# Moving the latent value projections behind the score matmuls and reordering each trip of the attention pipeline

A Trainium2 kernel in raw Bass, reviewed for correctness before it was run.

## The reference

~~~python
import math
import jax, jax.numpy as jnp
from jax import lax
import numpy as np
D_MODEL = 1024
BATCH = 1
SEQ = 1024
DEPTH = 1
HEAD_DIM = 64
D_MIX = D_MODEL
N_HEADS_A = 8
N_HEADS_B = 8
WIDTH_A = N_HEADS_A * HEAD_DIM
WIDTH_B = N_HEADS_B * HEAD_DIM
ROT_DIM = HEAD_DIM // 4
ROPE_THETA = 500000.0
DILATED_PATTERNS = ((128, 1), (512, 4), (2048, 16))
WIN_BLOCK = 128
KV_LATENT = 128
IDX_HEADS = 4
IDX_DIM = 64
TOPK_MAX = 256
Q_BLOCK = 128
EPS = 1e-6
IN_SPLITS = (WIDTH_A, WIDTH_A, WIDTH_A, WIDTH_A,
             WIDTH_B, KV_LATENT, WIDTH_B,
             IDX_HEADS * IDX_DIM, IDX_DIM, IDX_HEADS)
D_IN = sum(IN_SPLITS)
kernel_name = "hybrid_dilated_window_dsa_parallel_heads"
def rmsnorm(x, g):
    xf = x.astype(jnp.float32)
    y = xf * lax.rsqrt(jnp.mean(xf * xf, axis=-1, keepdims=True) + EPS)
    return (y * g.astype(jnp.float32)).astype(x.dtype)
def rope_tables(positions):
    inv_freq = ROPE_THETA ** (-jnp.arange(0, ROT_DIM, 2, dtype=jnp.float32) / ROT_DIM)
    ang = positions.astype(jnp.float32)[..., None] * inv_freq
    return jnp.cos(ang), jnp.sin(ang)
def apply_rope(x, cos, sin):
    half = ROT_DIM // 2
    xr = x[..., :ROT_DIM].astype(jnp.float32)
    x1, x2 = xr[..., :half], xr[..., half:]
    rot = jnp.concatenate([x1 * cos - x2 * sin, x2 * cos + x1 * sin], axis=-1)
    return jnp.concatenate([rot.astype(x.dtype), x[..., ROT_DIM:]], axis=-1)
def split_columns(proj):
    offs = [int(v) for v in np.cumsum(IN_SPLITS)[:-1]]
    return jnp.split(proj, offs, axis=-1)
def dilated_window_pattern(q, k, v, dilation, steps):
    B, S, H, D = q.shape
    n = S // dilation
    nb = -(-n // WIN_BLOCK)
    npad = nb * WIN_BLOCK
    def to_sub(t):
        t = t.reshape(B, n, dilation, H, D)
        return jnp.pad(t, ((0, 0), (0, npad - n), (0, 0), (0, 0), (0, 0)))
    def band(t):
        tp = jnp.pad(t, ((0, 0), (WIN_BLOCK, 0), (0, 0), (0, 0), (0, 0)))
        tp = tp.reshape(B, nb + 1, WIN_BLOCK, dilation, H, D)
        return jnp.concatenate([tp[:, :-1], tp[:, 1:]], axis=2)
    qb = to_sub(q).reshape(B, nb, WIN_BLOCK, dilation, H, D)
    kb = band(to_sub(k))
    vb = band(to_sub(v))
    s = jnp.einsum('bnqrhd,bnkrhd->bnrhqk', qb, kb).astype(jnp.float32) * (D ** -0.5)
    qi = jnp.arange(WIN_BLOCK)[:, None]
    kj = jnp.arange(2 * WIN_BLOCK)[None, :]
    diff = qi + WIN_BLOCK - kj
    key_step = jnp.arange(nb)[:, None, None] * WIN_BLOCK - WIN_BLOCK + kj[None]
    mask = (diff >= 0) & (diff <= steps) & (key_step >= 0)
    s = jnp.where(mask[None, :, None, None], s, -jnp.inf)
    m = jnp.max(s, axis=-1, keepdims=True)
    p = jnp.exp(s - m)
    l = jnp.sum(p, axis=-1, keepdims=True)
    o = jnp.einsum('bnrhqk,bnkrhd->bnqrhd', (p / l).astype(v.dtype), vb)
    lse = (m + jnp.log(l))[..., 0]
    o = o.reshape(B, npad, dilation, H, D)[:, :n].reshape(B, S, H, D)
    lse = lse.transpose(0, 1, 4, 2, 3).reshape(B, npad, dilation, H)[:, :n].reshape(B, S, H)
    return o, lse
def dilated_mixture(q, k, v):
    outs, lses = [], []
    for window, dilation in DILATED_PATTERNS:
        o, lse = dilated_window_pattern(q, k, v, dilation, window // dilation)
        outs.append(o)
        lses.append(lse)
    alpha = jax.nn.softmax(jnp.stack(lses, axis=-1), axis=-1)
    o = jnp.stack(outs, axis=-1).astype(jnp.float32)
    return jnp.einsum('bshdp,bshp->bshd', o, alpha).astype(q.dtype)
def indexed_sparse_attention(q, k, latent, iq, ik, iw):
    B, S, HB, D = q.shape
    n_blocks = S // Q_BLOCK
    topk = min(TOPK_MAX, S // 4)
    b_idx = jnp.arange(B)[:, None, None]
    key_pos = jnp.arange(S)
    def to_blocks(t):
        return jnp.swapaxes(t.reshape((B, n_blocks, Q_BLOCK) + t.shape[2:]), 0, 1)
    def block_fn(args):
        qb, iqb, iwb, start = args
        t = start + jnp.arange(Q_BLOCK)
        sc_idx = jnp.einsum('bqhd,bsd->bqhs', iqb, ik).astype(jnp.float32)
        index_score = jnp.einsum('bqhs,bqh->bqs', jax.nn.relu(sc_idx), iwb.astype(jnp.float32))
        admissible = key_pos[None, None, :] <= t[None, :, None]
        index_score = jnp.where(admissible, index_score, -jnp.inf)
        _, sel = lax.top_k(index_score, topk)
        valid = sel <= t[None, :, None]
        k_sel = k[b_idx, sel]
        v_sel = latent[b_idx, sel]
        s = jnp.einsum('bqhd,bqkd->bqhk', qb, k_sel).astype(jnp.float32) * (D ** -0.5)
        s = jnp.where(valid[:, :, None, :], s, -jnp.inf)
        p = jax.nn.softmax(s, axis=-1).astype(v_sel.dtype)
        return jnp.einsum('bqhk,bqkc->bqhc', p, v_sel)
    starts = jnp.arange(n_blocks, dtype=jnp.int32) * Q_BLOCK
    out = lax.map(block_fn, (to_blocks(q), to_blocks(iq), to_blocks(iw), starts))
    return jnp.swapaxes(out, 0, 1).reshape(B, S, HB, latent.shape[-1])
def setup_inputs(seed: int = 0) -> dict:
    key = jax.random.key(seed)
    ks = jax.random.split(key, 12)
    x = jax.random.normal(ks[0], (BATCH, SEQ, D_MODEL), jnp.float32)
    start = jax.random.randint(ks[1], (BATCH, 1), 0, 4096, dtype=jnp.int32)
    positions = (start + jnp.arange(SEQ, dtype=jnp.int32)[None, :]).astype(jnp.int32)
    def gain(k, n):
        return 1.0 + 0.01 * jax.random.normal(k, (DEPTH, n), jnp.float32)
    return {
        "x": x,
        "positions": positions,
        "norm_in_gain": gain(ks[2], D_MODEL),
        "w_in": jax.random.normal(ks[3], (DEPTH, D_MODEL, D_IN), jnp.float32) * D_MODEL ** -0.5,
        "kv_norm_gain": gain(ks[4], KV_LATENT),
        "w_uk": jax.random.normal(ks[5], (DEPTH, KV_LATENT, HEAD_DIM), jnp.float32) * KV_LATENT ** -0.5,
        "w_uv": jax.random.normal(ks[6], (DEPTH, N_HEADS_B, KV_LATENT, HEAD_DIM), jnp.float32) * KV_LATENT ** -0.5,
        "idx_k_norm_gain": gain(ks[7], IDX_DIM),
        "branch_norm_gain_a": gain(ks[8], WIDTH_A),
        "branch_norm_gain_b": gain(ks[9], WIDTH_B),
        "w_out": jax.random.normal(ks[10], (DEPTH, D_MIX, D_MODEL), jnp.float32) * D_MIX ** -0.5,
        "final_norm_gain": 1.0 + 0.01 * jax.random.normal(ks[11], (D_MODEL,), jnp.float32),
    }
def reference(x, positions, norm_in_gain, w_in, kv_norm_gain, w_uk, w_uv, idx_k_norm_gain,
              branch_norm_gain_a, branch_norm_gain_b, w_out, final_norm_gain):
    B, S, _ = x.shape
    cos, sin = rope_tables(positions)
    cos_h, sin_h = cos[:, :, None, :], sin[:, :, None, :]
    h = x
    for layer in range(DEPTH):
        u = rmsnorm(h, norm_in_gain[layer])
        proj = u @ w_in[layer]
        qa, ka, va, za, qb, ckv, zb, iq, ik, iw = split_columns(proj)
        qa = apply_rope(qa.reshape(B, S, N_HEADS_A, HEAD_DIM), cos_h, sin_h)
        ka = apply_rope(ka.reshape(B, S, N_HEADS_A, HEAD_DIM), cos_h, sin_h)
        va = va.reshape(B, S, N_HEADS_A, HEAD_DIM)
        o_a = dilated_mixture(qa, ka, va).reshape(B, S, WIDTH_A)
        y_a = rmsnorm(o_a * jax.nn.silu(za), branch_norm_gain_a[layer])
        qb = apply_rope(qb.reshape(B, S, N_HEADS_B, HEAD_DIM), cos_h, sin_h)
        ckv = rmsnorm(ckv, kv_norm_gain[layer])
        kb = apply_rope(ckv @ w_uk[layer], cos, sin)
        iq = apply_rope(iq.reshape(B, S, IDX_HEADS, IDX_DIM), cos_h, sin_h)
        ik = apply_rope(rmsnorm(ik, idx_k_norm_gain[layer]), cos, sin)
        iw = iw * (IDX_HEADS ** -0.5 * IDX_DIM ** -0.5)
        o_lat = indexed_sparse_attention(qb, kb, ckv, iq, ik, iw)
        o_b = jnp.einsum('bshc,hcd->bshd', o_lat, w_uv[layer]).reshape(B, S, WIDTH_B)
        y_b = rmsnorm(o_b * jax.nn.silu(zb), branch_norm_gain_b[layer])
        h = h + jnp.concatenate([y_a, y_b], axis=-1) @ w_out[layer]
    return rmsnorm(h, final_norm_gain)
_drawn_inputs = setup_inputs
def setup_inputs(seed=0):
    import zlib
    import numpy as np
    out = dict(_drawn_inputs(seed))
    spreads = {}
    factors = {'kv_norm_gain': 19.118,
     'branch_norm_gain_a': 64.0,
     'branch_norm_gain_b': 64.0,
     'final_norm_gain': 31.992}
    for name, (base, spread) in spreads.items():
        noise = np.random.default_rng([zlib.crc32(name.encode()), seed]).standard_normal(out[name].shape)
        drawn = base * np.exp(spread * noise) if base else spread * noise
        out[name] = __import__('jax').numpy.asarray(drawn.astype(out[name].dtype))
    for name, factor in factors.items():
        out[name] = (out[name] * factor).astype(out[name].dtype)
    return out
~~~

## The kernel before

This version passed the check below.

Parts that the change does not touch are left out, as marked.

~~~python
import math
import numpy as np
import concourse.bass as bass
from concourse import mybir
from contextlib import ExitStack
F32 = mybir.dt.float32
F32R = mybir.dt.float32r
BF16 = mybir.dt.bfloat16
I32 = mybir.dt.int32
U8 = mybir.dt.uint8
ALU = mybir.AluOpType
ACT = mybir.ActivationFunctionType
P = 128
SEQ = 1024
D = 1024
HD = 64
HA = HB = 8
WIDTH = HA * HD
ROT, HALF = HD // 4, HD // 8
IH = 4
LAT = 128
TOPK = min(256, SEQ // 4)
EPS = 1e-6
THETA = 500000.0
PATTERNS = ((128, 1), (512, 4), (2048, 16))
SPLITS = (WIDTH, WIDTH, WIDTH, WIDTH, WIDTH, LAT, WIDTH, IH * HD, HD, IH)
OFF = [0]
# ... lines 28 to 30 left out
T = SEQ // P
KT = D // P
SCALE = HD ** -0.5
BIG = 1e30
FILL = -3e38
IDXW = IH * HD + HD + IH + LAT
CH_IDX, CH_QA, CH_KA, CH_VA, CH_QB, CH_ZA, CH_ZB, CH_OUT0, CH_OUT1 = range(9)
NIN = 7
CHUNK_COL = {CH_QA: QA0, CH_KA: KA0, CH_VA: VA0, CH_QB: QB0, CH_ZA: ZA0, CH_ZB: ZB0}
CHUNK_W = [IDXW] + [512] * 8
CI_IQ, CI_IK, CI_IW, CI_CKV = 0, IH * HD, IH * HD + HD, IH * HD + HD + IH
NSTAGE = 3
SPILL = 4
SEL = range(TOPK // P, T)
NSEL = len(SEL)
SOFF = {}
# ... lines 47 to 49 left out
    _o += (_t + 1) * P
STOT = _o
IDX_GROUPS = [(t, k0, min(512, (t + 1) * P - k0)) for t in SEL for k0 in range(0, (t + 1) * P, 512)]
TORD = (7, 0, 6, 1, 5, 2, 4, 3)
HEADS = HA + HB
UNITS = [(head, t) for head in range(HEADS) for t in TORD]
NU = len(UNITS)
TIE_PARTS = 6
TIE_AT = {3 + 5 * n // 3: n for n in range(TIE_PARTS * NSEL)}
LAG_T, LAG_V = 3, 4
SM_SLOTS, PT_SLOTS = 4, 3
PT_PARTS = [[(b, min(4, t + 1 - b)) for b in range(0, t + 1, 4)] for _, t in UNITS]
def prep_names(head):
    return [("q", head, g) for g in range(2)] + [("k", head, g) for g in range(2) if head < HA]
def side_uses(i):
    if i >= NU:
        return []
    head, j = divmod(i, T)
    names = []
    if head == 0 and j < 2:
        names.append(("kbt", j))
    if head + 1 < HEADS and 2 <= j < 2 + len(prep_names(head + 1)):
        names.append(prep_names(head + 1)[j - 2])
    if 1 <= i <= 3:
        names += [("vb", n) for n in range(3 * i - 3, min(3 * i, T))]
    if head >= HA and j == 6:
        names.append(("ya", head - HA))
    return names
IDX_STEPS = {(CH_QA, 1, 3): [("ckv", 0)], (CH_QA, 1, 4): [("ckv", 1)],
             (CH_QA, 1, 5): [("ik", 0), ("ik", 1)], (CH_QA, 1, 6): [("iq", SEL[0])]}
for _i, (_t, _k0, _w) in enumerate(IDX_GROUPS):
    for _h in range(IH):
        _at = (CH_QA * 4 + 1) * KT + 7 + (IH * _i + _h) // 2
        _names = IDX_STEPS.setdefault((_at // (4 * KT), _at // KT % 4, _at % KT), [])
        if _h == 0 and _k0 == 0 and _t + 1 in SEL:
            _names.append(("iq", _t + 1))
        _names.append(("score", _i, _h))
IDX_STEPS[CH_VA, 0, 3] = [("kb",)]
X_STEPS = {(p, k): 2 * p + 2 + n for p in range(T // 2 - 1) for n, k in enumerate((1, 4) if p else (3, 6))}
IDX_TILES = ((0, T - 4), (T - 4, T - 2), (T - 2, T))
def transpose_uses():
    uses = [(("rows",), "V")]
    for t in range(T):
        uses += [(("x", t, g), "V") for g in range(2)]
        if t == 1:
            uses.append((("gains",), "V"))
    for key in sorted(IDX_STEPS):
        uses += [(n, "A" if n[0] in ("ckv", "kb") else "V") for n in IDX_STEPS[key] if n[0] != "score"]
    uses += [(n, "V") for n in prep_names(0)]
    for i in range(NU + LAG_T):
        uses += [(n, "A" if n[0] == "vb" else "V") for n in side_uses(i)]
        if i >= LAG_T:
            u = i - LAG_T
            uses += [(("p", u, n), "A" if part == (0, 4) else "V") for n, part in enumerate(PT_PARTS[u])]
    uses += [(("yb", t), "V") for t in range(T)]
    return uses
USES = transpose_uses()
USE_AT = {name: n for n, (name, _) in enumerate(USES)}
def bank_ring():
    banks, before, last = [], [], {}
    first, end = USE_AT[("q", 0, 0)], USE_AT[("yb", 0)]
    for n in range(len(USES)):
        ring = (1, 6, 5) if first <= n < end else (1, 6)
        bank = ring[(n - first) % len(ring)]
        banks.append(bank)
        before.append(last.get(bank))
        last[bank] = n
    return banks, before
USE_BANK, USE_BEFORE = bank_ring()
def freed(n):
    return sum(e == "A" for _, e in USES[:n + 1]), sum(e == "V" for _, e in USES[:n + 1])
def rounded(n):
    return sum(e == "V" and name[0] not in ("p", "rows", "gains") for name, e in USES[:n + 1])
def hybrid_layer(nc, x, positions, norm_in_gain, w_in, kv_norm_gain, w_uk, w_uv, idx_k_norm_gain,
# ... lines 124 to 127 left out
    K = 1024
# ... lines 129 to 137 left out
    def sem(name):
        return ctx.enter_context(nc.semaphore(name))
    with ctx:
# ... lines 141 to 143 left out
        uk = sb("uk", [P, HD])
        uv = sb("uv", [P, HB, HD])
        g_kv = sb("g_kv", [P, LAT])
        g_ik = sb("g_ik", [P, HD])
# ... lines 148 to 158 left out
        iw = sb("iw", [P, T, IH])
        shift = sb("shift", [P, NU])
        denom = sb("denom", [P, HEADS, T])
        rden = sb("rden", [P, HEADS, T])
# ... lines 163 to 179 left out
        R = o + (32 + 2 * NSTAGE) * K
        uhi = at("uhi", [P, KT, SEQ], F32R, R)
        ulo = at("ulo", [P, KT, SEQ], F32R, R + 32 * K)
        vb = at("vb", [P, T, WIDTH], F32, R)
        khi = at("khi", [P, 2, SEQ], F32R, R + 16 * K)
        klo = at("klo", [P, 2, SEQ], F32R, R + 24 * K)
# ... lines 186 to 189 left out
        Q = R + 64 * K
# ... lines 191 to 194 left out
        S = Q + 32 * K
        score = at("score", [P, STOT], F32, S)
        ckvT = at("ckvT", [P, SEQ], F32, S + 17 * K)
        xsq = at("xsq", [P, 2, D], BF16, S + 17 * K)
        dist = at("dist", [P, SEQ], I32, S)
# ... lines 200 to 205 left out
        V = S + 21 * K
# ... lines 207 to 213 left out
        W = V + 24 * K
# ... lines 215 to 241 left out
        psum = ctx.enter_context(nc.psum_tensor("psum", [P, 8, 512], F32))
        PROJ_BANKS = ((0, 7), (4, 5))
        OBANK = (0, 7)
        OUT_BANKS = ((4, 5), (2, 3), (0, 7))
        q_dram = nc.dram_tensor("qb_spill", [T, P, WIDTH], F32, kind="Internal").ap()
        z_dram = [nc.dram_tensor(f"z{b}_spill", [T, P, WIDTH], F32, kind="Internal").ap() for b in range(2)]
# ... lines 248 to 260 left out
        s_rs = sem("x_rstd")
        s_tr = sem("transposed")
        s_hi = sem("rounded_part")
        s_fa = sem("freed_by_act")
# ... lines 265 to 286 left out
        s_kbr = sem("kb_roped")
        s_sc = sem("scores")
        s_mk = sem("masked")
        s_ex = sem("exps")
# ... lines 291 to 310 left out
        def w_landing(n):
# ... lines 312 to 315 left out
            return wraw[:, m % NSTAGE, :], s_w[m % NSTAGE], 16 * (m // NSTAGE + 1)
        def tbank(name, lanes=slice(0, P)):
            return psum[lanes, USE_BANK[USE_AT[name]], :]
        def mask_of(head, t):
# ... lines 320 to 330 left out
        def _(sp):
            def load_w(g):
# ... lines 333 to 337 left out
                if c == CH_IDX:
                    sp.dma_start(dst[:, 0:CI_CKV], w_in[0, rows, IQ0:D_IN]).then_inc(sw, 16)
                    sp.dma_start(dst[:, CI_CKV:IDXW], w_in[0, rows, CKV0:CKV0 + LAT]).then_inc(sw, 16)
                elif c < NIN:
                    sp.dma_start(dst, w_in[0, rows, CHUNK_COL[c]:CHUNK_COL[c] + 512]).then_inc(sw, 16)
                else:
# ... lines 344 to 359 left out
            sp.dma_start(uk[:, :], w_uk[0]).then_inc(s_small, 16)
            sp.dma_start(uv[:, :, :], w_uv[0].rearrange("h c d -> c h d")).then_inc(s_small, 16)
            def store_spill(c, t):
                n = (c - CH_QB) * T + t
# ... lines 364 to 379 left out
            for n in range(SPILL):
                sp.wait_ge(s_spill[n], 16 * 3 * T // SPILL)
            sp.wait_ge(s_tr, USE_AT[("k", HA - 1, 1)] + 1)
            sp.dma_start(qb[:, :, :], q_dram.rearrange("t p n -> p t n")).then_inc(s_qb, 16)
            def load_za(t):
# ... lines 385 to 401 left out
            sp.dma_start(fgain[:, :], final_norm_gain.unsqueeze(0).to_broadcast([P, D])).then_inc(s_gend, 16)
            sp.wait_ge(s_tr, USE_AT[("ya", T - 1)] + 1)
            sp.wait_ge(s_yss, T)
            for n in range(T // 2):
                load_residual(1, n)
            sp.wait_ge(s_mk, NU)
            for n in range(T // 2):
                load_residual(0, n)
# ... lines 410 to 418 left out
        def _(pool):
# ... lines 420 to 466 left out
            def double(head):
# ... lines 468 to 470 left out
                if head >= 2:
                    pool.wait_ge(s_tr, USE_AT[("k", head - 2, 1)] + 1)
                src = ka[:, :, head * HD:(head + 1) * HD].unsqueeze(2).to_broadcast([P, T, 2, HD])
                g.tensor_copy(kdup[:, head % 2] if head else kdup0[:, :, :, :], src).then_inc(s_kd, 1)
# ... lines 475 to 538 left out
        def _(act):
            a = nc.scalar
            def w_high(n):
# ... lines 542 to 547 left out
                if c == CH_OUT1:
                    act.wait_ge(s_pv, NU)
                elif c:
                    if k < KT - 1:
                        act.wait_ge(s_wused, (c - 1) * (KT - 1) + k + 1)
# ... lines 553 to 555 left out
            def part_high(name, dst):
                act.wait_ge(s_tr, USE_AT[name] + 1)
                a.activation(dst, tbank(name, slice(0, dst.shape[0])), ACT.Copy).then_inc(s_hi, 1)
            def bank_copy(name, dst):
                act.wait_ge(s_tr, USE_AT[name] + 1)
                a.activation(dst, tbank(name)[:, 0:dst.free_size()], ACT.Copy).then_inc(s_fa, 1)
            def squares(t):
                if t >= 2:
# ... lines 564 to 582 left out
            def evac(c, t):
                act.wait_ge(s_proj, c * T + t + 1)
                fn, n = ACT.Copy, (c - CH_QB) * T + t
                if c == CH_IDX:
                    act.wait_ge(s_rs, t + 1)
                    dst = proji[:, t, :]
                elif c in (CH_QA, CH_KA):
                    dst = (qa if c == CH_QA else ka)[:, t, :]
                elif c == CH_VA:
                    act.wait_ge(s_isum, IH * len(IDX_GROUPS))
                    dst = va[:, t, :]
# ... lines 594 to 599 left out
            def idx_step(name):
                if name[0] == "ckv":
                    bank_copy(name, ckvT[:, name[1] * 512:(name[1] + 1) * 512])
                elif name[0] == "kb":
                    act.wait_ge(s_tr, USE_AT[name] + 1)
                    src = tbank(name).rearrange("p (t d) -> p t d", d=HD).unsqueeze(2).to_broadcast([P, T, 2, HD])
                    a.activation(kb[:, :, :, :], src, ACT.Copy).then_inc(s_fa, 1)
                elif name[0] == "ik":
                    part_high(name, ikhi[:, name[1] * 512:(name[1] + 1) * 512])
                elif name[0] == "iq":
                    t = name[1]
                    if t - 2 in SEL:
                        last = max(i for i, grp in enumerate(IDX_GROUPS) if grp[0] == t - 2)
                        act.wait_ge(s_isc, IH * (last + 1))
                    part_high(name, iqst[0:HD, t % 2, :])
                else:
                    n, w = IH * name[1] + name[2], IDX_GROUPS[name[1]][2]
                    act.wait_ge(s_isc, n + 1)
                    if n >= 4:
                        act.wait_ge(s_isum, n - 3)
                    a.activation(relu[:, n % 4, 0:w], psum[:, 2 + n % 2, 0:w], ACT.Relu).then_inc(s_rel, 1)
            for c in range(NIN):
                for p in range(4):
                    for k in range(KT):
                        if k == (KT - 2 if p == 3 and c > CH_QA else KT - 1):
                            evac(c, 2 * p)
                            evac(c, 2 * p + 1)
                        if c == 0 and (p, k) in X_STEPS:
                            x_high(X_STEPS[p, k])
                            squares(X_STEPS[p, k])
                        if p == 3 and (c + 1) * KT + k < CH_OUT0 * KT + KT - 2:
                            w_high((c + 1) * KT + k)
                        for name in IDX_STEPS.get((c, p, k), ()):
                            idx_step(name)
            def side(name):
                kind, head = name[0], name[1]
                if kind == "vb":
                    bank_copy(name, vb[:, head, :])
                    return
                if kind == "kbt":
                    part_high(name, kbhi[:, head * 512:(head + 1) * 512])
                    return
                if kind == "ya":
                    part_high(name, yhi[0][:, :, head * P:(head + 1) * P])
                    return
                cols = slice(name[2] * 512, (name[2] + 1) * 512)
                if head >= 2:
                    act.wait_ge(s_sc, T * (head - 1))
                part_high(name, qst[0:HD, head % 2, cols] if kind == "q" else khi[:, head % 2, cols])
            def y_squares(b, t):
                n = b * T + t
                if b == 0:
                    act.wait_ge(s_ya, t + 1)
                if n >= 2:
                    act.wait_ge(s_yss, n - 1)
                a.activation(ysq[:, n % 2, :], (qa if b == 0 else qb)[:, t, :], ACT.Square,
                             accum_out=ms_y[:, n:n + 1]).then_inc(s_yss, 1)
            for name in prep_names(0):
                side(name)
            w_high(CH_OUT0 * KT + KT - 2)
            w_high(CH_OUT0 * KT + KT - 1)
            for i in range(NU + LAG_T):
                for name in side_uses(i):
                    side(name)
                if i >= LAG_T:
                    u = i - LAG_T
                    for n, (b, nb) in enumerate(PT_PARTS[u]):
                        if USES[USE_AT[("p", u, n)]][1] == "A":
                            if u >= PT_SLOTS:
                                act.wait_ge(s_pv, u - PT_SLOTS + 1)
                            bank_copy(("p", u, n), pt[:, u % PT_SLOTS, b * P:(b + nb) * P])
                if i < NU:
                    head, t = UNITS[i]
                    act.wait_ge(s_mk, i + 1)
                    v = sm[:, i % SM_SLOTS, 0:(t + 1) * P]
                    a.activation(v, v, ACT.Exp, bias=shift[:, i:i + 1], scale=-1.0,
                                 accum_out=denom[:, head, t:t + 1]).then_inc(s_ex, 1)
                    if head >= HA and i % T == T - 1:
                        y_squares(0, head - HA)
            def yb_high(t):
                part_high(("yb", t), yhi[1][:, :, t * P:(t + 1) * P])
            yb_high(0)
            yb_high(1)
            act.wait_ge(s_yb, HB)
            for t in range(T):
                if t >= 2:
                    yb_high(t)
                y_squares(1, t)
                w_high(CH_OUT1 * KT + t)
            for n in range(2 * T):
                c, t = divmod(n, T)
                act.wait_ge(s_h, n + 1)
                if n >= 2:
                    act.wait_ge(s_hs, n - 1)
                a.activation(ysq[:, n % 2, :], hres[c][:, t, :], ACT.Square, accum_out=ms_o[:, n:n + 1])\
                    .then_inc(s_hs, 1)
        @block.tensor
        def _(pe):
            te = nc.tensor
            def bank_free(name):
                before = USE_BEFORE[USE_AT[name]]
                if before is not None:
# ... lines 702 to 706 left out
            def turn(name, tiles):
                bank_free(name)
                b = tbank(name)
                for j, v in enumerate(tiles):
                    ins = te.matmul(b[0:v.shape[1], j * P:(j + 1) * P], v, ident[:, :], start=True, stop=True,
                                    is_transpose=True)
                ins.then_inc(s_tr, 1)
            def both(v):
                return v.rearrange("p a d -> p (a d)")
# ... lines 716 to 719 left out
            def gains_turn():
                pe.wait_ge(s_gains, 32)
                bank_free(("gains",))
                te.matmul(tbank(("gains",))[:, 0:KT], gyr[:, :], ident[0:T, 0:T], start=True, stop=True,
                          is_transpose=True).then_inc(s_tr, 1)
            def pair(c, p, src_ready):
                q = c * 4 + p
# ... lines 727 to 729 left out
                for k in range(KT):
                    if p == 0:
                        pe.wait_ge(s_wsplit, c * KT + k + 1)
                    for t in (2 * p, 2 * p + 1):
                        dst, cols = proj_bank(c, t), slice(t * P, (t + 1) * P)
                        if k == 0:
                            src_ready(t)
                        te.matmul(dst, uhi[:, k, cols], whi[:, k, 0:w], start=(k == 0), stop=False)
                        te.matmul(dst, uhi[:, k, cols], wlo[:, k, 0:w], start=False, stop=False)
                        ins = te.matmul(dst, ulo[:, k, cols], whi[:, k, 0:w], start=False, stop=(k == KT - 1))
                        if k == KT - 1:
                            ins.then_inc(s_proj, 1)
                        elif p == 3 and t == T - 1:
                            ins.then_inc(s_wused, 1)
                    if c == 0 and (p, k) in X_STEPS:
                        if (p, k) == min(X_STEPS):
                            gains_turn()
                        x_turn(X_STEPS[p, k])
                    for name in IDX_STEPS.get((c, p, k), ()):
                        idx_step(name)
            def idx_step(name):
                if name[0] == "ckv":
                    pe.wait_ge(s_ni, 4 * (name[1] + 1))
                    turn(name, [proji[:, 4 * name[1] + j, CI_CKV:IDXW] for j in range(4)])
                elif name[0] == "kb":
                    bank_free(name)
                    pe.wait_ge(s_fa, freed(USE_AT[("ckv", 1)])[0])
                    for t in range(T):
                        ins = te.matmul(tbank(name)[:, t * HD:(t + 1) * HD], ckvT[:, t * P:(t + 1) * P], uk[:, :],
                                        start=True, stop=True)
                    ins.then_inc(s_tr, 1)
                elif name[0] == "ik":
                    pe.wait_ge(s_ikd, 1)
                    turn(name, [both(ikdup[:, 4 * name[1] + j]) for j in range(4)])
                elif name[0] == "iq":
                    pe.wait_ge(s_roi, name[1] + 1)
                    turn(name, [proji[:, name[1], h * HD:(h + 1) * HD] for h in range(IH)])
                else:
                    _, i, h = name
                    t, k0, w = IDX_GROUPS[i]
                    n = IH * i + h
                    if k0 == 0 and h == 0:
                        pe.wait_ge(s_fv, freed(USE_AT[("iq", t)])[1])
                    if n >= 2:
                        pe.wait_ge(s_rel, n - 1)
                    dst, q = psum[:, 2 + n % 2, 0:w], iqst[:, t % 2, h * P:(h + 1) * P]
                    te.matmul(dst, q, ikhi[:, k0:k0 + w], start=True, stop=False)
                    te.matmul(dst, q, iklo[:, k0:k0 + w], start=False, stop=True).then_inc(s_isc, 1)
            pe.wait_ge(s_const, 3 + HALF + 3 + 1)
            pe.wait_ge(s_posf, 1)
            for n, v in enumerate((ginr, posf)):
                ins = te.matmul(tbank(("rows",))[:, n * T:(n + 1) * T], v[:, :], ident[0:T, 0:T], start=True,
                                stop=True, is_transpose=True)
            ins.then_inc(s_tr, 1)
            x_turn(0)
            x_turn(1)
            for c in range(NIN):
                for p in range(4):
                    pair(c, p, lambda t: pe.wait_ge(s_fv, freed(USE_AT[("x", t, 1)])[1]) if c == 0 else None)
            def side(name):
                kind, head = name[0], name[1]
                if kind == "vb":
                    bank_free(name)
                    te.matmul(tbank(name), ckvT[:, head * P:(head + 1) * P],
                              uv[:, :, :].rearrange("p h d -> p (h d)"), start=True, stop=True).then_inc(s_tr, 1)
                elif kind == "ya":
                    pe.wait_ge(s_ya, head + 1)
                    turn(name, [qa[:, head, j * P:(j + 1) * P] for j in range(4)])
                elif kind == "kbt":
                    pe.wait_ge(s_kbr, 4 * (head + 1))
                    turn(name, [both(kb[:, 4 * head + j]) for j in range(4)])
                else:
                    if head == HA and kind == "q":
                        pe.wait_ge(s_qb, 16)
                    if kind == "k":
                        pe.wait_ge(s_kd, head + 1)
                        twice = kdup[:, head % 2] if head else kdup0[:, :, :, :]
                        turn(name, [both(twice[:, 4 * name[2] + j]) for j in range(4)])
                        return
                    src = qa if head < HA else qb
                    cols = slice(head % HA * HD, (head % HA + 1) * HD)
                    turn(name, [src[:, 4 * name[2] + j, cols] for j in range(4)])
            def scores(i):
                head, t = UNITS[i]
                n = (t + 1) * P
                if i >= 2:
                    pe.wait_ge(s_mk, i - 1)
                if i % T == 0:
                    pe.wait_ge(s_fv, freed(USE_AT[prep_names(head)[-1]])[1])
# ... lines 819 to 821 left out
                for k0 in range(0, n, 512):
                    w = min(512, n - k0)
                    dst = psum[:, 2 + 2 * (i % 2) + k0 // 512, 0:w]
                    hi = (khi[:, head % 2, :] if head < HA else kbhi)[:, k0:k0 + w]
                    lo = (klo[:, head % 2, :] if head < HA else kblo)[:, k0:k0 + w]
                    te.matmul(dst, q, hi, start=True, stop=False)
                    ins = te.matmul(dst, q, lo, start=False, stop=True)
                ins.then_inc(s_sc, 1)
            def p_turn(u):
                pe.wait_ge(s_ex, u + 1)
                for n, (b, nb) in enumerate(PT_PARTS[u]):
                    turn(("p", u, n), [sm[:, u % SM_SLOTS, (b + j) * P:(b + j + 1) * P] for j in range(nb)])
            def values(u):
                head, t = UNITS[u]
                by_act, by_dve = freed(USE_AT[("p", u, len(PT_PARTS[u]) - 1)])
                pe.wait_ge(s_fa, by_act)
                pe.wait_ge(s_fv, by_dve)
                if u % T == 0 and head >= 2:
                    pe.wait_ge(s_on, head - 1)
                v = va if head < HA else vb
                cols = slice(head % HA * HD, (head % HA + 1) * HD)
                dst = psum[:, OBANK[head % 2], t * HD:(t + 1) * HD]
                for b in range(t + 1):
                    ins = te.matmul(dst, pt[:, u % PT_SLOTS, b * P:(b + 1) * P], v[:, b, cols],
                                    start=(b == 0), stop=(b == t))
                ins.then_inc(s_pv, 1)
            pe.wait_ge(s_rope, 2 * T)
            for n, name in enumerate(prep_names(0)):
                if n == 2:
                    pe.wait_ge(s_pev, NIN * T)
                side(name)
            for i in range(NU + LAG_V):
                for name in side_uses(i):
                    side(name)
                if LAG_T <= i < NU + LAG_T:
                    p_turn(i - LAG_T)
                if i < NU:
                    scores(i)
                if i >= LAG_V:
                    values(i - LAG_V)
            def yb_turn(t):
                if t == 0:
                    pe.wait_ge(s_yb, HB)
                turn(("yb", t), [qb[:, t, j * P:(j + 1) * P] for j in range(4)])
            def out_part(n, b):
                c, t = CH_OUT0 + n // T, n % T
                hi, lo = w_split(c)
                if b == 0 and n == 0:
                    pe.wait_ge(s_fv, freed(USE_AT[("ya", T - 1)])[1])
                if b == 0 and n == 2:
                    pe.wait_ge(s_on, HEADS)
                if b == 0 and n >= 3:
                    pe.wait_ge(s_h, n - 2)
                if b == 1 and c == CH_OUT0:
                    pe.wait_ge(s_fv, freed(USE_AT[("yb", t)])[1])
                dst, cols = psum[:, OUT_BANKS[n % 3][b], :], slice(t * P, (t + 1) * P)
                for j in range(KT // 2):
                    k = b * KT // 2 + j
                    if t == 0:
                        pe.wait_ge(s_wsplit, c * KT + k + 1)
                    te.matmul(dst, yhi[b][:, j, cols], hi[:, k, :], start=(j == 0), stop=False)
                    te.matmul(dst, yhi[b][:, j, cols], lo[:, k, :], start=False, stop=False)
                    ins = te.matmul(dst, ylo[b][:, j, cols], hi[:, k, :], start=False, stop=(j == KT // 2 - 1))
                if b == 1:
                    ins.then_inc(s_proj, 1)
# ... lines 887 to 902 left out
        def _(dve):
# ... lines 904 to 909 left out
            def part_low(name, dst, hi, lanes=slice(0, P)):
                dve.wait_ge(s_hi, rounded(USE_AT[name]))
                v.tensor_tensor(dst, tbank(name, lanes), hi.bitcast(F32), ALU.subtract).then_inc(s_fv, 1)
            dve.wait_ge(s_rows, 32)
            v.tensor_copy(posf[:, :], posr[:, :]).then_inc(s_posf, 1)
            dve.wait_ge(s_tr, USE_AT[("rows",)] + 1)
            v.tensor_copy(ginT[:, :], tbank(("rows",))[:, 0:T])
            v.tensor_copy(post[:, :], tbank(("rows",))[:, T:2 * T]).then_inc(s_fv, 1)
            def x_mean(t):
                dve.wait_ge(s_ss, t + 1)
# ... lines 920 to 925 left out
            def angles():
# ... lines 927 to 940 left out
                top = float(np.float32(3.1415925))
                step(v.tensor_scalar(ang[:, :, :], ang[:, :, :], top, -top, ALU.min, ALU.max))
                step(v.tensor_scalar(turns[:, :, :], ang[:, :, :], -1.0, None, ALU.mult))
                step(v.tensor_tensor(ang2[:, :, :], ang[:, :, :], turns[:, :, :], ALU.max))
# ... lines 945 to 965 left out
            u_low(1)
            dve.wait_ge(s_tr, USE_AT[("gains",)] + 1)
            v.tensor_copy(gyT[:, :], tbank(("gains",))[:, 0:KT]).then_inc(s_fv, 1)
            angles()
            x_mean(0)
# ... lines 971 to 1006 left out
            for key in sorted(IDX_STEPS):
                for name in IDX_STEPS[key]:
                    if name[0] == "ik":
                        cols = slice(name[1] * 512, (name[1] + 1) * 512)
                        part_low(name, iklo[:, cols], ikhi[:, cols])
                    elif name[0] == "iq":
                        q = iqst[:, name[1] % 2, :]
                        part_low(name, q[HD:P], q[0:HD], slice(0, HD))
                    elif name[0] == "score":
                        _, i, h = name
                        t, k0, w = IDX_GROUPS[i]
# ... lines 1018 to 1060 left out
            def tie_step(n):
# ... lines 1062 to 1064 left out
                if n == 0:
                    dve.wait_ge(s_wsplit, (NIN + 1) * KT)
                if part == -1:
                    step(v.tensor_scalar(rank[:, 0:w], s, candf(j), None, ALU.is_gt, ALU.add,
                                         accum_out=cnt[:, j:j + 1]))
                    step(v.tensor_scalar(need[:, j:j + 1], cnt[:, j:j + 1], -1.0, float(TOPK),
                                         ALU.mult, ALU.add))
                elif part == 0:
                    step(v.tensor_scalar(eq[:, 0:w], s, candf(j), None, ALU.is_equal))
                elif part == 1:
                    step(v.tensor_tensor_scan(rank[:, 0:w], eq[:, 0:w], eq[:, 0:w], 0.0, ALU.add, ALU.max))
                elif part == 2:
                    step(v.scalar_tensor_tensor(eq[:, 0:w], rank[:, 0:w], need[:, j:j + 1], eq[:, 0:w],
                                                ALU.is_le, ALU.mult))
                elif part == 3:
                    step(v.scalar_tensor_tensor(s, s, candf(j), eq[:, 0:w], ALU.is_gt, ALU.add))
                else:
                    step(v.tensor_scalar(s, s, BIG, -BIG, ALU.mult, ALU.add))
            def y_low(name, b, t):
                cols = slice(t * P, (t + 1) * P)
                part_low(name, ylo[b][:, :, cols], yhi[b][:, :, cols])
            def side(name):
                kind, head = name[0], name[1]
                if kind == "vb":
                    return
                if kind == "kbt":
                    cols = slice(head * 512, (head + 1) * 512)
                    part_low(name, kblo[:, cols], kbhi[:, cols])
                    return
                if kind == "ya":
                    y_low(name, 0, head)
                    return
                cols = slice(name[2] * 512, (name[2] + 1) * 512)
                if kind == "q":
                    q = qst[:, head % 2, cols]
                    part_low(name, q[HD:P], q[0:HD], slice(0, HD))
                else:
                    part_low(name, klo[:, head % 2, cols], khi[:, head % 2, cols])
            def mask(i):
                head, t = UNITS[i]
                n = (t + 1) * P
                dve.wait_ge(s_sc, i + 1)
                if i >= SM_SLOTS:
                    dve.wait_ge(s_tr, USE_AT[("p", i - SM_SLOTS, len(PT_PARTS[i - SM_SLOTS]) - 1)] + 1)
                b = 2 + 2 * (i % 2)
                src = psum[:, b:b + 2, :].rearrange("p a b -> p (a b)")[:, 0:n]
                v.tensor_tensor_reduce(out=sm[:, i % SM_SLOTS, 0:n], in0=src, in1=mask_of(head, t), scale=-SCALE,
                                       scalar=3e38, op0=ALU.add, op1=ALU.min,
                                       accum_out=shift[:, i:i + 1]).then_inc(s_mk, 1)
            def normalise(head):
                dve.wait_ge(s_pv, T * (head + 1))
                dve.wait_ge(s_ex, T * (head + 1))
                v.reciprocal(rden[:, head, :], denom[:, head, :]).then_inc(s_rd, 1)
                dve.wait_ge(s_rd, head + 1)
                dst = (qa if head < HA else qb)[:, :, head % HA * HD:(head % HA + 1) * HD]
                src = psum[:, OBANK[head % 2], :].rearrange("p (t d) -> p t d", d=HD)
                v.tensor_tensor(dst, src, rden[:, head, :].unsqueeze(2).to_broadcast([P, T, HD]), ALU.mult)\
                    .then_inc(s_on, 1)
                if head >= HA:
                    m = head - HA
                    dve.wait_ge(s_on, head + 1)
                    dve.wait_ge(s_zb[m % 2], 16 * (m // 2 + 1))
                    v.tensor_tensor(dst, dst, zb_in[:, m % 2, :, :], ALU.mult).then_inc(s_yb, 1)
            for name in prep_names(0):
                side(name)
            for i in range(NU + LAG_T):
                for name in side_uses(i):
                    side(name)
                if i >= LAG_T:
                    u = i - LAG_T
                    for n, (b, nb) in enumerate(PT_PARTS[u]):
                        name = ("p", u, n)
                        if USES[USE_AT[name]][1] == "V":
                            dve.wait_ge(s_tr, USE_AT[name] + 1)
                            if u >= PT_SLOTS:
                                dve.wait_ge(s_pv, u - PT_SLOTS + 1)
                            v.tensor_copy(pt[:, u % PT_SLOTS, b * P:(b + nb) * P], tbank(name)[:, 0:nb * P])\
                                .then_inc(s_fv, 1)
                if i < NU:
                    mask(i)
                if i in TIE_AT:
                    tie_step(TIE_AT[i])
                if i >= T + LAG_V and (i - LAG_V) % T == 0:
                    normalise((i - LAG_V) // T - 1)
            normalise(HEADS - 1)
            def residual(n):
                c, t = divmod(n, T)
                dve.wait_ge(s_proj, NIN * T + n + 1)
                if t % 2 == 0:
                    dve.wait_ge(s_xr[c][t // 2], 16)
                if c == 0:
                    dve.wait_ge(s_yr, t + 2)
                d = hres[c][:, t, :]
                part_a, part_b = (psum[:, bank, :] for bank in OUT_BANKS[n % 3])
                v.scalar_tensor_tensor(d, part_a, rs_y[:, t:t + 1], d, ALU.mult, ALU.add).then_inc(s_h0, 1)
                dve.wait_ge(s_h0, n + 1)
                v.scalar_tensor_tensor(d, part_b, rs_y[:, T + t:T + t + 1], d, ALU.mult, ALU.add).then_inc(s_h, 1)
            y_low(("yb", 0), 1, 0)
            y_low(("yb", 1), 1, 1)
            for t in range(T):
                residual(t)
                if t + 2 < T:
                    y_low(("yb", t + 2), 1, t + 2)
# ... lines 1168 to 1179 left out
_INS = ["x", "positions", "norm_in_gain", "w_in", "kv_norm_gain", "w_uk", "w_uv", "idx_k_norm_gain",
        "branch_norm_gain_a", "branch_norm_gain_b", "w_out", "final_norm_gain"]
def kernel(**inputs):
# ... lines 1183 to 1188 left out
    for name in _INS:
        a = _np.ascontiguousarray(inputs[name])
        arrays[f"in_{name}"] = a
        args.append(nc.dram_tensor(f"in_{name}", a.shape, _mybir.dt.from_np(a.dtype), kind="ExternalInput").ap())
    args.append(nc.dram_tensor("out", (1, SEQ, D), F32, kind="ExternalOutput").ap())
# ... lines 1194 to 1197 left out
~~~

## The change

The change takes the eight `vb` projections out of the side work of trips 1 to 3 and gives them their own list, `late_uses`, served in trips 0 to 2 after the trip's score matmuls. The tensor engine now issues `scores(i)` ahead of the projections and of the probability transposes, so the vector engine gets its next tile of scores sooner. The vector engine masks that tile before copying out transposed probabilities, and the scalar engine evacuates the projections after the trip's exponential. The transpose-bank ring and its counts are rebuilt from the new order.

~~~diff
--- before.py
+++ after.py
@@ -69,13 +69,13 @@
     if head == 0 and j < 2:
         names.append(("kbt", j))
     if head + 1 < HEADS and 2 <= j < 2 + len(prep_names(head + 1)):
         names.append(prep_names(head + 1)[j - 2])
-    if 1 <= i <= 3:
-        names += [("vb", n) for n in range(3 * i - 3, min(3 * i, T))]
     if head >= HA and j == 6:
         names.append(("ya", head - HA))
     return names
+def late_uses(i):
+    return [("vb", n) for n in range(3 * i, min(3 * i + 3, T))]
 IDX_STEPS = {(CH_QA, 1, 3): [("ckv", 0)], (CH_QA, 1, 4): [("ckv", 1)],
              (CH_QA, 1, 5): [("ik", 0), ("ik", 1)], (CH_QA, 1, 6): [("iq", SEL[0])]}
 for _i, (_t, _k0, _w) in enumerate(IDX_GROUPS):
     for _h in range(IH):
@@ -96,9 +96,9 @@
     for key in sorted(IDX_STEPS):
         uses += [(n, "A" if n[0] in ("ckv", "kb") else "V") for n in IDX_STEPS[key] if n[0] != "score"]
     uses += [(n, "V") for n in prep_names(0)]
     for i in range(NU + LAG_T):
-        uses += [(n, "A" if n[0] == "vb" else "V") for n in side_uses(i)]
+        uses += [(n, "V") for n in side_uses(i)] + [(n, "A") for n in late_uses(i)]
         if i >= LAG_T:
             u = i - LAG_T
             uses += [(("p", u, n), "A" if part == (0, 4) else "V") for n, part in enumerate(PT_PARTS[u])]
     uses += [(("yb", t), "V") for t in range(T)]
@@ -632,11 +632,8 @@
                         for name in IDX_STEPS.get((c, p, k), ()):
                             idx_step(name)
             def side(name):
                 kind, head = name[0], name[1]
-                if kind == "vb":
-                    bank_copy(name, vb[:, head, :])
-                    return
                 if kind == "kbt":
                     part_high(name, kbhi[:, head * 512:(head + 1) * 512])
                     return
                 if kind == "ya":
@@ -673,8 +670,10 @@
                     act.wait_ge(s_mk, i + 1)
                     v = sm[:, i % SM_SLOTS, 0:(t + 1) * P]
                     a.activation(v, v, ACT.Exp, bias=shift[:, i:i + 1], scale=-1.0,
                                  accum_out=denom[:, head, t:t + 1]).then_inc(s_ex, 1)
+                for name in late_uses(i):
+                    bank_copy(name, vb[:, name[1], :])
                     if head >= HA and i % T == T - 1:
                         y_squares(0, head - HA)
             def yb_high(t):
                 part_high(("yb", t), yhi[1][:, :, t * P:(t + 1) * P])
@@ -785,15 +784,15 @@
             x_turn(1)
             for c in range(NIN):
                 for p in range(4):
                     pair(c, p, lambda t: pe.wait_ge(s_fv, freed(USE_AT[("x", t, 1)])[1]) if c == 0 else None)
+            def b_values(name):
+                bank_free(name)
+                te.matmul(tbank(name), ckvT[:, name[1] * P:(name[1] + 1) * P],
+                          uv[:, :, :].rearrange("p h d -> p (h d)"), start=True, stop=True).then_inc(s_tr, 1)
             def side(name):
                 kind, head = name[0], name[1]
-                if kind == "vb":
-                    bank_free(name)
-                    te.matmul(tbank(name), ckvT[:, head * P:(head + 1) * P],
-                              uv[:, :, :].rearrange("p h d -> p (h d)"), start=True, stop=True).then_inc(s_tr, 1)
-                elif kind == "ya":
+                if kind == "ya":
                     pe.wait_ge(s_ya, head + 1)
                     turn(name, [qa[:, head, j * P:(j + 1) * P] for j in range(4)])
                 elif kind == "kbt":
                     pe.wait_ge(s_kbr, 4 * (head + 1))
@@ -852,12 +851,14 @@
                 side(name)
             for i in range(NU + LAG_V):
                 for name in side_uses(i):
                     side(name)
+                if i < NU:
+                    scores(i)
+                for name in late_uses(i):
+                    b_values(name)
                 if LAG_T <= i < NU + LAG_T:
                     p_turn(i - LAG_T)
-                if i < NU:
-                    scores(i)
                 if i >= LAG_V:
                     values(i - LAG_V)
             def yb_turn(t):
                 if t == 0:
@@ -1084,10 +1085,8 @@
                 cols = slice(t * P, (t + 1) * P)
                 part_low(name, ylo[b][:, :, cols], yhi[b][:, :, cols])
             def side(name):
                 kind, head = name[0], name[1]
-                if kind == "vb":
-                    return
                 if kind == "kbt":
                     cols = slice(head * 512, (head + 1) * 512)
                     part_low(name, kblo[:, cols], kbhi[:, cols])
                     return
@@ -1129,8 +1128,10 @@
                 side(name)
             for i in range(NU + LAG_T):
                 for name in side_uses(i):
                     side(name)
+                if i < NU:
+                    mask(i)
                 if i >= LAG_T:
                     u = i - LAG_T
                     for n, (b, nb) in enumerate(PT_PARTS[u]):
                         name = ("p", u, n)
@@ -1139,10 +1140,8 @@
                             if u >= PT_SLOTS:
                                 dve.wait_ge(s_pv, u - PT_SLOTS + 1)
                             v.tensor_copy(pt[:, u % PT_SLOTS, b * P:(b + nb) * P], tbank(name)[:, 0:nb * P])\
                                 .then_inc(s_fv, 1)
-                if i < NU:
-                    mask(i)
                 if i in TIE_AT:
                     tie_step(TIE_AT[i])
                 if i >= T + LAG_V and (i - LAG_V) % T == 0:
                     normalise((i - LAG_V) // T - 1)
~~~

## The check

The check is the build for the chip, then a run in the instruction-level simulator with its race detector on. The run must end, and the outputs must be finite and agree with the reference within bounds. The ways it can end:

A. it passes
B. a data race: two accesses to the same memory (SBUF, PSUM or DRAM) that nothing orders, a PSUM bank conflict among them
C. a semaphore race: a wait that different increments can meet, or an increment or clear that is not ordered with a wait and can change what the wait sees
D. deadlock or hang: instructions wait on each other for ever, whether the build finds the cycle, the simulator stops, or the run times out
E. NaN or inf turns up in an output or on the way
F. wrong values: finite, but they differ from the reference by more than the check allows
G. a read of memory that was never written or still holds another tile's data, or an access out of bounds
H. the build refuses the kernel: no space, an operand or instruction that the hardware rules do not allow, or a check of the builder such as low-precision accumulation
I. the chip stops the program with an error

## The review, before the run

**Use order against engine order.** `transpose_uses` now lists side, late, then `p` for each trip. PE runs side, `scores(i)`, `b_values`, `p_turn`, which is the same order for ring uses. ACT runs its late copies after its `p` copies, but late work exists only at i = 0, 1, 2 (blocks 0–2, 3–5, 6–7) and `p` starts at i = 3. The `s_fa` count therefore stays in list order. For i ≥ 3 `range(3 * i, min(3 * i + 3, T))` is empty.

**Bank ring.** From `("q", 0, 0)` the banks run q 1, q 6, k 5, k 1, kbt0 6, vb0 5, vb1 1, vb2 6, kbt1 5, vb3 1, vb4 6, vb5 5.
- vb0 needs k0 freed, vb1 needs k1, and vb2 needs kbt0, which DVE frees in its trip-0 `side`.
- kbt1 needs vb0 copied. ACT does that after exp(0), which needs `mask(0)` and through it `scores(0)`, and PE has already issued those. There is no cycle.
- Bank 5 does not meet the scores. Odd trips have t = 0..3, so n ≤ 512 and they stay in bank 4. The last projections' use of bank 5 is covered by `pe.wait_ge(s_pev, NIN * T)`.

**`vb` over `uhi`.** `vb` shares bytes with `uhi`. `bank_copy` waits for `s_tr` from a matmul issued after every projection, so the earlier start is safe. `values` reads `vb` only for heads 8 and up, behind `freed(...)`, which counts these copies.

**DVE order.** `mask(i)` now precedes the copy of p(i−3).
- The mask waits for `s_sc >= i + 1` and for the transpose of p(i−4), which PE issues in trip i−1.
- `scores(i)` waits for mask(i−2) and, when `i % T == 0`, also on `s_fv`.
- `values(i-4)` waits for copies made in trip i−1.
- Slots of `sm` and `pt` keep their old guards. No cycle appears.

**The ACT loop body deserves the least trust.** Before the change, these two lines were the tail of `if i < NU:`:

`if head >= HA and i % T == T - 1:`
`    y_squares(0, head - HA)`

The new `for name in late_uses(i):` is inserted above them at the indentation of `if i < NU:`. The two old lines keep their deeper indentation, so they now belong to the `for` body. That body runs only for i = 0, 1, 2. There `head` is 0 and `i % T` is 0, 1 or 2, so the condition is never true. In the trips that should call it (i = 71, 79, …, 127) the list is empty. `y_squares(0, ·)` is called zero times instead of eight.

**Counts on `s_yss`.** Its visible increments are all in `y_squares`.
- Eight increments from branch A are missing.
- After the loop, ACT runs `yb_high(0)`, `yb_high(1)`, waits for `s_yb`, then calls `y_squares(1, 0)` with n = 8.
- `if n >= 2: act.wait_ge(s_yss, n - 1)` asks for 7 while the semaphore is 0.
- The only instructions that could raise it are behind this wait on the same engine, so ACT stops for good.
- SP also stops at `sp.wait_ge(s_yss, T)`, before the residual loads, so `residual(0)` on DVE never gets its `s_xr`; nor does it get its row scale.

The branch-A columns of `ms_y` are also never written. The norm that reads them should wait on the same semaphore, so the stall comes before any bad read. SP's stall likewise keeps it from overwriting anything early, so no race should precede the hang.

**Numerics, shapes.** The matmul operands and the copy destination `vb[:, name[1], :]` are unchanged. Nothing new arises for dtypes or space.

Chances: A 2%, B 2%, C 1%, D 92%, E 0.5%, F 1%, G 1%, H 0.4%, I 0.1%.

Forecast: D

## The result

The version deadlocked.

~~~text
DeadlockException: Deadlock detected!
simulate(): machine quiescent with 55 timeline(s) still parked — deadlock:
  core 0 I-2369: parked on DeviceAcquire { device: Engine { engine: Activation, component: WAIT_STAGE }, role: OTHER, parts: DeviceParts { mask: 65535, mode: 0 } }
  core 0 I-2369: parked on SemWait { wait: SyncWait { sync_type: semaphore, id: 171, ant_name: Some("y_squares"), wait_mode: sem_ge_imm, wait_value: Some(7), wait_reg: None }, receive_overhead_ns: 8 }
  core 0 I-2371: parked on DeviceAcquire { device: Engine { engine: Activation, component: WAIT_STAGE }, role: OTHER, parts: DeviceParts { mask: 65535, mode: 0 } }
  core 0 I-2373: parked on DeviceAcquire { device: Engine { engine: Activation, component: WAIT_STAGE }, role: OTHER, parts: DeviceParts { mask: 65535, mode: 0 } }
  core 0 I-382: parked on SemWait { wait: SyncWait { sync_type: semaphore, id: 171, ant_name: Some("y_squares"), wait_mode: sem_ge_imm, wait_value: Some(8), wait_reg: None }, receive_overhead_ns: 0 }
  core 0 I-7174: parked on DeviceAcquire { device: Engine { engine: PE, component: WAIT_STAGE }, role: OTHER, parts: DeviceParts { mask: 65535, mode: 0 } }
  core 0 I-7174: parked on SemWait { wait: SyncWait { sync_type: semaphore, id: 184, ant_name: Some("residual_added"), wait_mode: sem_ge_imm, wait_value: Some(1), wait_reg: None }, receive_overhead_ns: 29 }
  core 0 I-7175: parked on DeviceAcquire { device: Engine { engine: PE, component: WAIT_STAGE }, role: OTHER, parts: DeviceParts { mask: 65535, mode: 0 } }
  core 0 I-7176: parked on DeviceAcquire { device: Engine { engine: PE, component: WAIT_STAGE }, role: OTHER, parts: DeviceParts { mask: 65535, mode: 0 } }
  core 0 I-7177: parked on DeviceAcquire { device: Engine { engine: PE, component: WAIT_STAGE }, role: OTHER, parts: DeviceParts { mask: 65535, mode: 0 } }
  core 0 I-7178: parked on DeviceAcquire { device: Engine { engine: PE, component: WAIT_STAGE }, role: OTHER, parts: DeviceParts { mask: 65535, mode: 0 } }
  core 0 I-7179: parked on DeviceAcquire { device: Engine { engine: PE, component: WAIT_STAGE }, role: OTHER, parts: DeviceParts { mask: 65535, mode: 0 } }
  core 0 I-7180: parked on DeviceAcquire { device: Engine { engine: PE, component: WAIT_STAGE }, role: OTHER, parts: DeviceParts { mask: 65535, mode: 0 } }
  core 0 I-7181: parked on DeviceAcquire { device: Engine { engine: PE, component: WAIT_STAGE }, role: OTHER, parts: DeviceParts { mask: 65535, mode: 0 } }
  core 0 I-7185: parked on DeviceAcquire { device: Engine { engine: PE,
~~~

## The repair

A later version passed the same check. Against the failing version:

~~~diff
--- before.py
+++ after.py
@@ -665,22 +665,22 @@
                             if u >= PT_SLOTS:
                                 act.wait_ge(s_pv, u - PT_SLOTS + 1)
                             bank_copy(("p", u, n), pt[:, u % PT_SLOTS, b * P:(b + nb) * P])
                 if i < NU:
                     head, t = UNITS[i]
                     act.wait_ge(s_mk, i + 1)
                     v = sm[:, i % SM_SLOTS, 0:(t + 1) * P]
                     a.activation(v, v, ACT.Exp, bias=shift[:, i:i + 1], scale=-1.0,
                                  accum_out=denom[:, head, t:t + 1]).then_inc(s_ex, 1)
+                    if head >= HA and i % T == T - 1:
+                        y_squares(0, head - HA)
                 for name in late_uses(i):
                     bank_copy(name, vb[:, name[1], :])
-                    if head >= HA and i % T == T - 1:
-                        y_squares(0, head - HA)
             def yb_high(t):
                 part_high(("yb", t), yhi[1][:, :, t * P:(t + 1) * P])
             yb_high(0)
             yb_high(1)
             act.wait_ge(s_yb, HB)
             for t in range(T):
                 if t >= 2:
                     yb_high(t)
                 y_squares(1, t)
~~~

## Why

**The lines.** The failing version puts the new loop between the exponential and the call that followed it:

`                for name in late_uses(i):`
`                    bank_copy(name, vb[:, name[1], :])`
`                    if head >= HA and i % T == T - 1:`
`                        y_squares(0, head - HA)`

In the passing version the last two lines were the tail of `if i < NU:`. Their indentation did not change. A `for` header at the level of that `if` now stands above them, so they are part of its body.

**The count.** `late_uses(i)` is `range(3 * i, min(3 * i + 3, T))` with `T` = 8. It gives three, three and two entries for i = 0, 1, 2 and nothing afterwards. In those three trips `head` is 0, so `head >= HA` is false. The trips that meet the condition are i = 71, 79, …, 127, where the body does not run at all. `y_squares(0, ·)` is therefore emitted zero times instead of eight. Python raises no error, because `head` is already bound when the body runs.

**The stall.** In the order of the scalar engine's code:

1. The eight branch-A calls, each ending in `.then_inc(s_yss, 1)`, should come inside the main loop. They are missing.
2. After the loop come `yb_high(0)`, `yb_high(1)` and the wait on `s_yb`.
3. Then comes `y_squares(1, 0)`, where n = 1·8 + 0 = 8. Its guard `if n >= 2: act.wait_ge(s_yss, n - 1)` asks for 7.

The semaphore is still 0. The remaining visible increments stand behind this wait on the same engine. This is a missing increment, not a ring of engines: nothing is left that could release the waiter. The tool shows it as I-2369 on Activation, waiting for `y_squares` to reach 7.

**What follows from it.** SP reaches `sp.wait_ge(s_yss, T)`, which asks for 8, before either set of residual loads. I-382, waiting for `y_squares` to reach 8, fits that line. DVE's `residual(0)` waits on `s_xr[0][0]`, which a load behind the SP wait was to raise, so `s_h` gets no increment. PE reaches `out_part` with n = 3 and b = 0, whose `pe.wait_ge(s_h, n - 2)` asks for 1. That fits the PE entry on `residual_added` with value 1.

**The repair.** It moves the two lines back under `if i < NU:`, above the `for`, and changes nothing else. The eight calls return, `s_yss` reaches 8 from branch A, and both the wait for 7 and the wait for 8 can be met. It also restores the writes to the first eight columns of `ms_y`. This is a cure, since the missing work is done again. Placing the call before the copies has no further effect, because no trip does both.

The rest of the change stays as it was: the new list, `b_values`, `scores(i)` ahead of `p_turn`, and `mask(i)` ahead of the copies. A version that contains all of it passed, so none of it caused the deadlock.

**Not settled.** The printed part of the message does not name the engine of I-382, and most of the pool engine's waits are left out of the listing. So are the body of `load_residual`, taken here to raise `s_xr`, and the calls of `out_part`. The names given to `s_yss` and `s_h` are also in lines left out; they are matched here by value and engine. The tool text is cut off before any DVE entry, so DVE's place comes from the code.

## On a chip

Yes: the increments are absent from the program itself, so on a chip the scalar engine would wait for ever too and the execution would end in a timeout (not run). This rests on the code and on the Trainium skill's page "Debugging Trainium Hangs", which lists an unsatisfiable set of semaphore waits among the causes of a hang.

## The review in hindsight

The review was right. The deciding step was reading the indentation of two lines the diff prints only as context, "so they now belong to the `for` body", and then checking both conditions with numbers: trips 0 to 2 have `head` 0, and trips 71 to 127 have an empty list. From there it found n = 8 and a wait for 7 against 0, and the SP wait for 8. The message shows both values.

One step rested on something not visible. "The norm that reads them should wait on the same semaphore" concerns lines that are left out. It was marked as an expectation, and the deadlock result agrees with it. The row scale that DVE was said never to get also comes from left-out lines. The printed waits are enough without it: `residual(0)` stops at `s_xr[0][0]`, whose load, taken to be `load_residual(0, 0)` (its body is left out), stands behind the stalled SP wait.

## What to carry to other kernels

When a block is inserted just above the last lines of an indented body, check which header those unchanged lines now belong to; a diff shows them as context, yet their meaning can change. Then count how often each one runs, over every trip, before and after. For every semaphore raised there, compare each wait on it with the increments that can come before that wait: here zero visible increments could come before the waits for 7 and 8, though eight more stood behind the first of them.
